# A change to a kernel

A Trainium2 kernel in Tile. Each change is traced through the code before it is run; then its result is given, and at the end why.

## The inputs

From the reference program:

~~~python
D_MODEL = 1024
BATCH = 1
SEQ = 1024
DEPTH = 1
PLE_DIM = 256
CONV_WIDTH = 512
CONV_GROUPS = 8
CONV_K = 3
N_HEADS = 8
N_KV_HEADS = 2
HEAD_DIM = 64
GROUP_SIZE = N_HEADS // N_KV_HEADS
ATTN_WIDTH = N_HEADS * HEAD_DIM
KV_WIDTH = N_KV_HEADS * HEAD_DIM
MIX_WIDTH = CONV_WIDTH + ATTN_WIDTH
N_BRANCH = 3
IN_COLS = 3 * CONV_WIDTH + ATTN_WIDTH + 2 * N_BRANCH * KV_WIDTH + N_BRANCH * N_HEADS
CMP_LEN = 32
CMP_STRIDE = 16
SEL_BLOCK = 64
N_SEL = 8
WINDOW = 512
Q_BLOCK = 128
D_FF = 2816
FFN_K = 3
ROPE_THETA = 10000.0
EPS = 1e-6
NEG = -1e30
SEL_FORCE = 1e4
kernel_name = 'hybrid_shortconv_nsa_convffn_ple'
_first_inputs = setup_inputs
_narrow_inputs = setup_inputs
~~~

The reference program's inputs, by name, type and shape:

~~~text
x: float32 [1, 1024, 1024]
p: float32 [1, 1, 1024, 256]
g_mix: float32 [1, 1024]
w_in: float32 [1, 1024, 2840]
w_conv_mix: float32 [1, 3, 512]
cmp_pe_k: float32 [1, 32, 64]
cmp_w1_k: float32 [1, 2048, 64]
cmp_w2_k: float32 [1, 64, 64]
cmp_pe_v: float32 [1, 32, 64]
cmp_w1_v: float32 [1, 2048, 64]
cmp_w2_v: float32 [1, 64, 64]
g_gn_conv: float32 [1, 512]
g_gn_attn: float32 [1, 512]
w_out: float32 [1, 1024, 1024]
g_ffn: float32 [1, 1024]
w_up: float32 [1, 1024, 5632]
w_ffn_conv: float32 [1, 3, 5632]
w_down: float32 [1, 2816, 1024]
g_ple: float32 [1, 1024]
w_ple_gate: float32 [1, 1024, 1024]
w_ple_proj: float32 [1, 256, 1024]
g_final: float32 [1024]
~~~

## The kernel

This version passes the check below. Parts that the changes do not touch are left out, as marked.

~~~python
import math
from contextlib import ExitStack
import numpy as np
import concourse.bass as bass
import concourse.tile as tile
from concourse import mybir
from concourse._compat import with_exitstack
F32 = mybir.dt.float32
F32R = mybir.dt.float32r
I32 = mybir.dt.int32
AF = mybir.ActivationFunctionType
ALU = mybir.AluOpType
AX = mybir.AxisListType
P = 128
S = 1024
D = 1024
KC = D // P
CW = 512
NH = 8
HD = 64
NG = 2
DFF = 2816
NF = DFF // P
NI = S // P
NEG = -1e30
EPS = 1e-6
SCALE = HD ** -0.5
GS = 2
V_MIX, V_FFN, V_PLE, V_FIN, V_GNC, V_GNA, V_CONV, V_FCONV = 0, 8, 16, 24, 32, 36, 40, 52
NV = 52 + 3 * 2 * NF
@with_exitstack
def hybrid_layer(ctx: ExitStack, tc: tile.TileContext, xT, pT, w_in, w_vg, w_out, w_up, w_down,
# ... lines 33 to 35 left out
    const = ctx.enter_context(tc.tile_pool(name="const", bufs=1))
    small = ctx.enter_context(tc.tile_pool(name="small", bufs=2))
    pages = ctx.enter_context(tc.tile_pool(name="pages", bufs=1))
    psum = ctx.enter_context(tc.tile_pool(name="psum", bufs=1, space=bass.MemoryType.PSUM))
    dram = ctx.enter_context(tc.tile_pool(name="dram", bufs=1, space=bass.MemoryType.DRAM))
    mix, wstack = ExitStack(), ExitStack()
    mixp = mix.enter_context(tc.tile_pool(name="mix", bufs=1, side="right"))
    wpools = [wstack.enter_context(tc.tile_pool(name="weights", bufs=1))]
    def page(shape, name, dt=F32):
        return pages.tile(shape, dt, tag="pg", name=name, bufs=NPAGE)
    def wpage(shape, name, dt=F32):
        return wpools[-1].tile(shape, dt, tag="wt", name=name, bufs=NWT)
    def bank(name):
        return psum.tile([P, 512], F32, tag="pb", name=name, bufs=NPB)
    def sbank(name):
        return psum.tile([P, 512], F32, tag="sb", name=name, bufs=8 - NPB)
    def pair(name):
        return [sbank(f"{name}_0"), bank(f"{name}_1")]
    def f32(ap):
        return ap.bitcast(F32)
    def hs(hf):
        return slice(hf * 512, hf * 512 + 512)
    vec = const.tile([P, NV], F32, name="vec")
    load(vec, vecs)
    ident = const.tile([P, P], F32, name="ident")
    same = const.tile([P, P], F32, name="same")
    ones = const.tile([P, 2], F32, name="ones")
    nc.vector.memset(ones, 1.0)
    zero = const.tile([P, 1], F32, name="zero")
    nc.vector.memset(zero, 0.0)
    eps = const.tile([P, 1], F32, name="eps")
    nc.vector.memset(eps, EPS)
    warm = const.tile([P, 1], F32, name="warm")
    nc.scalar.activation(warm, zero, AF.Copy)
    def col(k):
        return vec[:, k:k + 1]
    lo_of = ["dve"]
    def split(x, hi, lo, hi_eng="act", lo_eng=None):
        if hi_eng == "act":
            nc.scalar.activation(hi, x, AF.Copy)
        else:
            nc.vector.tensor_copy(hi, x)
        (nc.gpsimd if (lo_eng or lo_of[0]) == "pool" else nc.vector).tensor_sub(lo, x, f32(hi))
    def split_gain(x, g, hi, lo):
        nc.scalar.activation(hi, x, AF.Copy, scale=g)
        nc.vector.scalar_tensor_tensor(lo, x, g, f32(hi), op0=ALU.mult, op1=ALU.subtract)
    opool = []
    order, src_of, raw_of, parts_of, got, sent = [], {}, {}, {}, [0], [0]
    hold = {"out00", "up0"}
    with_raw = {}
    def plan(key, src, n):
        order.append(key)
        src_of[key] = (src, n)
    def fetch(upto):
        while got[0] < min(upto, len(order)) and order[got[0]] not in hold:
            key = order[got[0]]
            got[0] += 1
            src, n = src_of[key]
            if key.startswith("out"):
                raw = opool[0].tile([P, n], F32, tag="or", name=f"{key}_r", bufs=2)
            else:
                raw = wpools[-1].tile([P, n], F32, tag="wr", name=f"{key}_r", bufs=NWR)
            load(raw, src)
            raw_of[key] = raw
    def send(upto):
        fetch(upto)
        while sent[0] < min(upto, got[0]):
# ... lines 103 to 106 left out
            if key.startswith("out"):
                hi, lo = (opool[0].tile([P, n], F32R, tag="ot", name=f"{key}_{u}", bufs=4) for u in "hl")
            else:
                hi = wpage([P, n], f"{key}_h", F32R)
                lo = wpage([P, n], f"{key}_l", F32R)
            split(raw, hi, lo, lo_eng="pool" if key[:2] in POOLK else None)
            parts_of[key] = (hi, lo)
            if key in with_raw:
                with_raw[key](raw)
    def weights(key, width=P, ahead=None):
        send(order.index(key) + 1 + (AHEAD if ahead is None else ahead))
        hi, lo = parts_of.pop(key)
        n = src_of[key][1] // width
        return [[t[:, k * width:(k + 1) * width] for k in range(n)] for t in (hi, lo)]
    def mm3(ps, wh, wl, mh, ml, start, stop):
        nc.tensor.matmul(ps, wh, mh, start=start, stop=False)
        nc.tensor.matmul(ps, wh, ml, start=False, stop=False)
        nc.tensor.matmul(ps, wl, mh, start=False, stop=stop)
    def proj(w, mov, ps_of, halves=(0, 1)):
        wh, wl = w
        mh, ml = mov
        n = len(wh)
        for hf in halves:
            for k in range(n):
                mm3(ps_of(hf), wh[k], wl[k], mh[k][:, hs(hf)], ml[k][:, hs(hf)], k == 0, k == n - 1)
    def both(ps):
        return lambda hf: ps[hf]
    def each(fn, out_, ps, *more):
        for hf in range(2):
            fn(out_[:, hs(hf)], ps[hf], *[m[:, hs(hf)] for m in more])
    def sumsq(acc, x, first, name, eng=None):
        if first:
            nc.scalar.activation(acc, x, AF.Square)
        else:
            sq = page([P, x.shape[-1]], name + "sq")
            nc.scalar.activation(sq, x, AF.Square)
            (eng or nc.vector).tensor_add(acc, acc, sq)
    def rsqrt(ms, n, name, eng=None):
        v = eng or nc.vector
        f = ms.shape[-1]
        if name not in NEWTON:
            rs = small.tile([P, 32], F32, tag="rr", name=name + "rr", bufs=1)[:, 0:f]
            nc.scalar.activation(rs, ms, AF.Sqrt, bias=eps, scale=1.0 / n)
            nc.vector.reciprocal(rs, rs)
            return rs
        bits = small.tile([P, 32], I32, tag="nb", name=name + "nb", bufs=1)[:, 0:f]
        x, y = (small.tile([P, 32], F32, tag="n" + u, name=name + "n" + u, bufs=1)[:, 0:f] for u in "xy")
        t = bits.bitcast(F32)
        v.tensor_scalar(x, ms, 1.0 / n, EPS, op0=ALU.mult, op1=ALU.add)
        v.tensor_scalar(bits, x.bitcast(I32), 1, None, op0=ALU.logical_shift_right)
        v.tensor_scalar(y.bitcast(I32), bits, -1.0, float(0x5F3759DF), op0=ALU.mult, op1=ALU.add)
        for _ in range(3):
            v.tensor_mul(t, y, y)
            v.scalar_tensor_tensor(t, t, -0.5, x, op0=ALU.mult, op1=ALU.mult)
            v.scalar_tensor_tensor(y, t, 1.5, y, op0=ALU.add, op1=ALU.mult)
        return y
    def rstd_steps(res, accs, n, name, room=page, also=None):
# ... lines 164 to 166 left out
        for q, acc in enumerate(accs):
            tr = page([P, t], f"{name}tr{q}")
            nc.vector.transpose(tr, acc)
            red = page([P, f], name + "red1") if q else small.tile([P, 32], F32, tag="red", name=name + "red", bufs=1)
            nc.vector.tensor_reduce(red[:, 0:f], tr.rearrange("p (f b) -> p f b", b=32), axis=AX.X, op=ALU.add)
            reds.append(red)
        yield
        ps = bank(name + "s")
# ... lines 175 to 177 left out
        rb = room([P, t], name + "rb")
        nc.vector.transpose(rb, rs.unsqueeze(2).to_broadcast([P, f, 32]))
        res.append(rb)
        if also:
            also(rs)
        yield
    def rstd_rows(accs, n, name, also=None):
        res = []
        for _ in rstd_steps(res, accs, n, name, page, also):
            pass
        return res[0]
    def plan_in(t):
        plan(f"in{t}", w_in[t], KC * P)
# ... lines 191 to 196 left out
    for a in range(0, KC, 3):
        n = min(3, KC - a) * 280
        plan(f"vg{a}", w_vg[:, a * 280:a * 280 + n], n)
    for j in range(4):
        for t in (16 + j, 8 + j, 12 + j):
            plan_in(t)
    for part in range(2):
        for c in range(KC):
            plan(f"out{part}{c}", w_out[c][:, part * 512:part * 512 + 512], 512)
    groups = [list(range(a, min(a + GS, NF))) for a in range(0, NF, GS)]
    for n in range(len(groups) + 1):
        if n < len(groups):
# ... lines 209 to 225 left out
    for t in range(2):
        raw = wpools[-1].tile([P, KC * P], F32, tag="wr", name=f"in{t}_r", bufs=NWR)
        first.append((raw, wpage([P, KC * P], f"in{t}_h", F32R), wpage([P, KC * P], f"in{t}_l", F32R)))
        parts_of[f"in{t}"] = first[t][1:]
    got[0] = sent[0] = 2
    cut = (slice(0, 2 * P), slice(2 * P, KC * P))
    def first_load(t, u):
        load(first[t][0][:, cut[u]], w_in[t][:, cut[u]])
    def first_split(t, u):
        split(*[v[:, cut[u]] for v in first[t]], hi_eng=HE[u])
    first_load(0, 0)
    load(xts[0][:, hs(0)], xT[0][:, hs(0)])
    load(xts[0][:, hs(1)], xT[0][:, hs(1)])
    if not ORD:
        first_load(1, 0)
    load(xts[1], xT[1])
# ... lines 242 to 249 left out
    for k in range(KC):
# ... lines 251 to 254 left out
        if k == 0:
# ... lines 256 to 258 left out
            first_split(1, 0)
        else:
            split_gain(xts[k], col(V_MIX + k), h_, l_)
        if k == 1:
            first_split(0, 1)
            first_split(1, 1)
    for k in range(KC):
        sumsq(xacc, xts[k], k == 0, f"x{k}", nc.gpsimd if k in XPOOL else nc.vector)
    xm = (xh, xl)
    cosr = page([P, S], "cosr")
# ... lines 269 to 274 left out
        for (wh, wl), ps in ((wa, pa), (wb, pb)):
            for hf in range(2):
                mm3(ps[hf], wh[k], wl[k], xh[k][:, hs(hf)], xl[k][:, hs(hf)], k == 0, k == KC - 1)
    rstd = const.tile([P, NI], F32, name="rstd")
    def columns(rs):
        for g in range(4):
            sl = slice(32 * g, 32 * g + 32)
            nc.scalar.activation(rstd[sl], rs[sl, g::4], AF.Copy)
    rb = rstd_rows([xacc], D, "x", columns)
    nc.vector.tensor_mul(cosr, cosr, rb)
    nc.gpsimd.tensor_mul(sinr, sinr, rb)
    def rope_pair(pa, pb, name):
        o1, o2, m1, m2 = (page([P, S], name + q) for q in ("o1", "o2", "m1", "m2"))
        each(nc.vector.tensor_mul, o1, pa, cosr)
        each(nc.vector.tensor_mul, o2, pa, sinr)
        each(nc.vector.tensor_mul, m1, pb, sinr)
        each(nc.vector.tensor_mul, m2, pb, cosr)
        nc.vector.tensor_sub(o1, o1, m1)
        nc.vector.tensor_add(o2, o2, m2)
        h1, l1, h2, l2 = (page([P, S], name + q, F32R) for q in ("h1", "l1", "h2", "l2"))
        split(o1, h1, l1, lo_eng="pool")
        split(o2, h2, l2, lo_eng="pool")
        return [h1, h2, l1, l2]
    ks = [page([P, S], f"ks{g}", F32R) for g in range(NG)]
    kw = [mixp.tile([P, NI, 192], F32R, name=f"kw{g}") for g in range(NG)]
    comps = rope_pair(pa, pb, "k")
    for q, o in enumerate(comps):
        for g in range(NG):
            load(f32(ks[g])[32 * q:32 * q + 32, :], f32(o)[32 * g:32 * g + 32, :])
            load(f32(kw[g])[32 * q:32 * q + 32, :, 0:P],
                 f32(o)[64 + 32 * g:96 + 32 * g, :].rearrange("p (i q) -> p i q", q=P))
    LP = S + 16
    cmp_stack = ExitStack()
    cmpp = cmp_stack.enter_context(tc.tile_pool(name="cmpp", bufs=1, side="right"))
    ckb = cmpp.tile([P, 2, 64], F32, name="ckb")
    load(ckb, rope_c)
    vc = mixp.tile([64, NG, HD], F32, name="vc")
    def cmp_proj(kind):
        n = "kv"[kind] + "cmp"
        pk = pair(n)
        proj(weights(f"in{2 + kind}"), xm, both(pk))
        kv = page([P, S], n + "kv")
        each(nc.vector.tensor_mul, kv, pk, rb)
        kh = page([P, S], n + "kh", F32R)
        kl = page([P, S], n + "kl", F32R)
        split(kv, kh, kl)
        return kh, kl
    def pe_part(kind):
        n = "kv"[kind] + "cmp"
        pe = cmpp.tile([P, 16], F32, name=n + "pe")
        load(pe, c_pe[kind])
        w1s[kind] = cmpp.tile([P, HD], F32, name=n + "w1s")
        def run(raw):
            w1p = page([P, 16, HD], n + "w1p")
            nc.vector.tensor_mul(w1p, raw.rearrange("p (q d) -> p q d", d=HD), pe.unsqueeze(2).to_broadcast([P, 16, HD]))
            nc.vector.tensor_reduce(w1s[kind], w1p.rearrange("p q d -> p d q"), axis=AX.X, op=ALU.add)
        with_raw[f"c1{kind}"] = run
    w1s = [None, None]
    pe_part(0)
    pe_part(1)
    def stack(kind, kh, kl):
        n = "kv"[kind] + "cmp"
        st = []
        for q, o in enumerate((kh, kl)):
            s = cmpp.tile([P, NG, LP], F32R, tag="kst", name=f"{n}st{q}", bufs=2)
            nc.vector.tensor_copy(s[:, :, S - 1:], zero.unsqueeze(2).to_broadcast([P, NG, LP - S + 1]))
            for g in range(NG):
                load(f32(s)[0:64, g, 0:S], f32(o)[64 * g:64 * g + 64, :])
                load(f32(s)[64:128, g, 0:S - 1], f32(o)[64 * g:64 * g + 64, 1:])
            st.append(s)
        return st
    def compress(kind, st):
        n = "kv"[kind] + "cmp"
        w1h, w1l = weights(f"c1{kind}", width=16 * HD)
        ph = bank(n + "h")
        for q in range(16):
# ... lines 351 to 355 left out
        bias = cmpp.tile([64, 1], F32, tag="b", name=n + "b")
        nc.vector.tensor_copy(bias, pbias[0:64, 0:1])
        hid = cmpp.tile([64, P], F32, tag="hid", name=n + "hid")
        nc.scalar.activation(hid, ph[0:64, 0:P], AF.Silu, bias=bias)
        hh = cmpp.tile([64, P], F32R, tag="hh", name=n + "hh")
        hl = cmpp.tile([64, P], F32R, tag="hl", name=n + "hl")
        split(hid, hh, hl, lo_eng="dve")
        w2 = cmpp.tile([64, 2 * P], F32, tag="w2", name=n + "w2")
        load(w2, c_w2[kind])
        w2h = cmpp.tile([64, 2 * P], F32R, tag="w2h", name=n + "w2h")
        w2l = cmpp.tile([64, 2 * P], F32R, tag="w2l", name=n + "w2l")
        split(w2, w2h, w2l, lo_eng="dve")
        po = bank(n + "o")
        if kind == 0:
# ... lines 370 to 372 left out
            ta = cmpp.tile([P, NG, 64], F32, name="kca")
            tb = ckb
            nc.vector.tensor_mul(ta, po[:, 0:P].rearrange("p (g c) -> p g c", g=NG),
                                 ckb[:, 0:1, :].to_broadcast([P, NG, 64]))
            nc.vector.tensor_mul(tb, po[:, P:2 * P].rearrange("p (g c) -> p g c", g=NG),
                                 ckb[:, 1:2, :].to_broadcast([P, NG, 64]))
            nc.vector.tensor_add(ta, ta, tb)
            kch = cmpp.tile([P, NG, 64], F32R, name="kch")
            kcl = cmpp.tile([P, NG, 64], F32R, name="kcl")
            split(ta, kch, kcl, lo_eng="dve")
            for g in range(NG):
                for o, r in ((kch, slice(0, 64)), (kcl, slice(64, 128))):
                    nc.scalar.activation(kw[g][r, :, P:192], f32(o)[r, g:g + 1, :].to_broadcast([64, NI, 64]),
                                         AF.Copy)
        else:
            for g in range(NG):
                mm3(po[0:64, g * 64:(g + 1) * 64], hh[:, g * 64:(g + 1) * 64], hl[:, g * 64:(g + 1) * 64],
                    w2h[:, 0:64], w2l[:, 0:64], True, True)
            nc.vector.tensor_copy(vc, po[0:64, 0:P].rearrange("p (g d) -> p g d", g=NG))
    qd = dram.tile([P, NG, 4, S], F32, name="qd")
    def queries(g, between=None):
        ps = []
        for q in range(2):
            t = pair(f"q{g}{q}")
            proj(weights(f"in{4 + 2 * g + q}"), xm, both(t))
            ps.append(t)
            if between and q == 0:
                between()
        parts = rope_pair(ps[0], ps[1], f"q{g}")
        send(sent[0] + 2)
        for q, o in enumerate(parts):
            load(qd[32 * q:32 * q + 32, g].rearrange("r a t -> a r t"), f32(o))
# ... lines 405 to 408 left out
    vst = stack(1, *vc_parts)
    queries(1, lambda: compress(1, vst))
    cmp_stack.close()
    halves = mix.enter_context(tc.tile_pool(name="halves", bufs=1, side="right"))
    def half(shape, name, dt=F32):
        return halves.tile(shape, dt, tag="hp", name=name, bufs=NHALF)
    vsw = [page([P, 4, 256], f"vsw{k}") for k in range(2)]
    gates = mixp.tile([P, NI, NH, 3], F32, name="gates")
# ... lines 417 to 421 left out
    for i in range(NI):
        sl = slice(i * P, (i + 1) * P)
        pv = bank(f"pv{i}")
        for k in range(KC):
            mm3(pv[:, 0:280], xh[k][:, sl], xl[k][:, sl], wvh[k], wvl[k], k == 0, k == KC - 1)
        nc.scalar.activation(vsw[i // 4][:, i % 4, :], pv[:, 0:256], AF.Copy, scale=rstd[:, i:i + 1])
        nc.scalar.activation(gates[:, i], pv[:, 256:280].rearrange("p (h b) -> p h b", b=3), AF.Sigmoid,
                             scale=rstd[:, i:i + 1])
    class Block:
        pass
    def q_load(i):
# ... lines 433 to 441 left out
        b.stat = mixp.tile([P, 11, NH], F32, bufs=2, tag="stat", name=f"stat{i}")
# ... lines 443 to 445 left out
    wm = mixp.tile([P, 640], F32, name="wm")
    load(wm, wmask)
    cm = mixp.tile([P, NI, 64], F32, name="cm")
    load(cm, cmask)
    c01 = mixp.tile([P, 64], F32, name="c01")
    load(c01, cones)
    tk = mixp.tile([P, 2, 4, 16], F32, name="tk")
    load(tk, topk)
    def bc(ap, n):
        return ap.unsqueeze(2).to_broadcast([P, ap.shape[1], n])
    def evac(out_, in_):
        nc.scalar.activation(out_, in_, AF.Copy)
    def score(b, ps, h, segs):
        for c0, n, k in segs:
            nc.tensor.matmul(ps[:, c0:c0 + n], b.qa[:, h, :], k, start=True, stop=False)
            nc.tensor.matmul(ps[:, c0:c0 + n], b.qb[:, h, :], k, start=False, stop=True)
    def factor(b, den, rec, branch, name):
        nc.vector.reciprocal(rec, den)
        cx = half([P, 4, NG, 64], f"{name}f{b.i}")
        for g in range(NG):
            nc.gpsimd.tensor_mul(cx[:, :, g, :], bc(rec[:, 4 * g:4 * g + 4], 64),
                                 bc(gates[:, b.i, 4 * g:4 * g + 4, branch], 64))
        return cx
    def nearest(b):
        i = b.i
        b.nw = nw = min(i + 1, 5)
        b.j0 = i + 1 - nw
        b.sc = mixp.tile([P, NH, 64], F32, bufs=2, tag="sc", name=f"sc{i}")
        b.pw = []
        b.rest = (nw - 1) * P if nw * P + 64 > 512 else 0
        n0 = (nw - 1) * P - b.rest
        n = n0 + P
        two = 2 if 2 * n + 128 <= 512 else 1
        for h in range(0, NH, two):
            ps = sbank(f"wl{i}_{h}")
            for k in range(two):
                g = (h + k) // 4
                c = k * (n + 64)
                score(b, ps, h + k, ([(c, n0, kw[g][:, b.j0:i, 0:P])] if n0 else []) + [(c + n0, 192, kw[g][:, i, :])])
            for k in range(two):
                if i == seq[0]:
                    w = spare[(h + k) // 2][:, (h + k) % 2, :]
                else:
                    w = probs.tile([P, 640], F32, tag="pw", name=f"pw{i}_{h + k}", bufs=NPW)
                c = k * (n + 64)
                acc = b.M_T if b.rest else b.M_W
                nc.vector.tensor_tensor_reduce(out=w[:, b.rest:b.rest + n], in0=ps[:, c:c + n], in1=wm[:, 640 - n:],
                                               op0=ALU.add, op1=ALU.min, scale=-SCALE, scalar=3e38,
                                               accum_out=acc[:, h + k:h + k + 1])
                b.pw.append(w)
                if not b.rest:
                    soft(b, h + k)
            v = ps[:, 0:two * (n + 64)].rearrange("p (k c) -> p k c", k=two)[:, :, n:]
            nc.vector.tensor_add(b.sc[:, h:h + two, :], v, cm[:, i:i + 1, :].to_broadcast([P, two, 64]))
            yield
    def soft(b, h):
        w = b.pw[h]
        nc.scalar.activation(w[:, :b.nw * P], w[:, :b.nw * P], AF.Exp, bias=b.M_W[:, h:h + 1], scale=-1.0,
                             accum_out=b.D_W[:, h:h + 1])
    def choose(b):
        i, sc = b.i, b.sc
        nc.vector.tensor_reduce(b.M_C, sc, axis=AX.X, op=ALU.max)
        yield
        nc.gpsimd.tensor_sub(sc, sc, bc(b.M_C, 64))
        yield
        nc.scalar.activation(sc, sc, AF.Exp, scale=SCALE)
        if i == 0:
            nc.vector.tensor_mul(sc, sc, c01[:, None, :].to_broadcast([P, NH, 64]))
        yield
        nc.vector.tensor_reduce(b.D_C, sc, axis=AX.X, op=ALU.add)
        if i == 0:
            nc.vector.tensor_scalar(b.D_C, b.D_C, 1e-30, None, op0=ALU.max)
        nc.vector.reciprocal(b.R_C, b.D_C)
        yield
        nc.gpsimd.tensor_mul(sc, sc, bc(b.R_C, 64))
        b.bias = None
        yield
        if i >= 4:
            imp = mixp.tile([P, NG, 64], F32, bufs=2, tag="imp", name=f"imp{i}")
            nc.vector.tensor_reduce(imp, sc.rearrange("p (g a) c -> p g c a", g=NG), axis=AX.X, op=ALU.add)
            s3 = mixp.tile([P, NG, 16], F32, bufs=2, tag="s3", name=f"s3{i}")
            iv = imp.rearrange("p g (n u) -> p g n u", u=4)
            nc.vector.tensor_reduce(s3, iv[:, :, :, 0:3], axis=AX.X, op=ALU.add)
            nc.vector.scalar_tensor_tensor(s3, iv[:, :, :, 3], 0.5, s3, op0=ALU.mult, op1=ALU.add)
            nc.vector.scalar_tensor_tensor(s3[:, :, 1:], iv[:, :, 0:15, 3], 0.5, s3[:, :, 1:], op0=ALU.mult,
                                           op1=ALU.add)
            nc.vector.tensor_mul(s3, s3, tk[:, 0, i - 4:i - 3, :].to_broadcast([P, NG, 16]))
            nc.vector.tensor_add(s3, s3, tk[:, 1, i - 4:i - 3, :].to_broadcast([P, NG, 16]))
            bias = b.bias = mixp.tile([P, NG, 16], F32, bufs=2, tag="selb", name=f"selb{i}")
            for g in range(NG):
                m8 = mixp.tile([P, 8], F32, bufs=2, tag="m8", name=f"m8{i}{g}")
                nc.vector.max(m8, s3[:, g, :])
                nc.vector.match_replace(out=bias[:, g, :], in_to_replace=m8, in_values=s3[:, g, :], imm_value=-3e38)
            nc.vector.tensor_scalar(bias, bias, -3e38, NEG, op0=ALU.not_equal, op1=ALU.mult)
        nc.gpsimd.tensor_mul(sc, sc, bc(gates[:, i, :, 0], 64))
        yield
    def window(b):
        i = b.i
        n = b.rest
        late = []
        for h in range(NH):
            if n:
                ps = sbank(f"w{i}_{h}")
                score(b, ps, h, [(0, n, kw[h // 4][:, b.j0:i, 0:P])])
                nc.vector.tensor_tensor_reduce(out=b.pw[h][:, :n], in0=ps[:, :n], in1=wm[:, 512 - n:512],
                                               op0=ALU.add, op1=ALU.min, scale=-SCALE, scalar=b.M_T[:, h:h + 1],
                                               accum_out=b.M_W[:, h:h + 1])
                late.append(h)
                if len(late) > LAGW:
                    soft(b, late.pop(0))
            yield
        for h in late:
            soft(b, h)
        b.cw = factor(b, b.D_W, b.C_W, 2, "w")
        yield
    def selected(b):
        i = b.i
        nk = (i + 1) * P
        b.ps = []
        if i > 4 and MK:
            mk = page([P, NG, nk - 512], f"mk{i}")
            nc.gpsimd.tensor_copy(mk[:, :, 0:nk - 640].rearrange("p g (n k) -> p g n k", k=64),
                                  b.bias[:, :, 8:2 * i].unsqueeze(3).to_broadcast([P, NG, 2 * i - 8, 64]))
            nc.gpsimd.tensor_copy(mk[:, :, nk - 640:], wm[:, None, 512:640].to_broadcast([P, NG, P]))
        def soft(h):
            w = b.ps[h]
            nc.scalar.activation(w[:, :nk], w[:, :nk], AF.Exp, bias=b.M_S[:, h:h + 1], scale=-1.0,
                                 accum_out=b.D_S[:, h:h + 1])
        for h in range(NH):
            g = h // 4
            w = page([P, S], f"ps{i}_{h}") if i >= 4 or i == seq[0] else probs.tile([P, 640], F32, tag="pw", name=f"ps{i}_{h}", bufs=NPW)
            m = [3e38, 0.0]
            n0 = i * P
            def part(c0, c1, in_, add, view):
                done = c1 == nk
                acc = (b.M_S if done else b.M_T if m[1] % 2 == 0 else b.M_U)[:, h:h + 1]
                nc.vector.tensor_tensor_reduce(out=view(w[:, c0:c1]), in0=view(in_), in1=add, op0=ALU.add, op1=ALU.min,
                                               scale=-SCALE, scalar=m[0], accum_out=acc)
                m[0] = acc
                m[1] += 1
            for c0 in range(0, nk, 512):
                c1 = min(c0 + 512, nk)
                ps = sbank(f"s{i}_{h}_{c0}")
                score(b, ps, h, [(0, c1 - c0, ks[g][:, c0:c1])])
                if b.bias is None:
                    part(c0, c1, ps[:, 0:c1 - c0], wm[:, 640 - nk:], lambda t: t)
                    continue
                if i > 4 and MK and c0:
                    part(c0, c1, ps[:, 0:c1 - c0], mk[:, g, :], lambda t: t)
                    continue
                e = min(c1, n0)
                if e > c0:
                    part(c0, e, ps[:, 0:e - c0], bc(b.bias[:, g, c0 // 64:e // 64], 64),
                         lambda t: t.rearrange("p (n k) -> p n k", k=64))
                if c1 > e:
                    part(e, c1, ps[:, e - c0:c1 - c0], wm[:, 512:640], lambda t: t)
            b.ps.append(w)
            if h >= LAGS:
                soft(h - LAGS)
            yield
        for h in range(NH - LAGS, NH):
            soft(h)
        b.cs = factor(b, b.D_S, b.C_S, 1, "s")
        yield
    def block_out(b, probs, nblk, vals, name):
        py = b.py = bank(f"{name}y{b.i}")
        todo = []
        def product():
            n, pts = todo.pop(0)
            for g in range(NG):
                nc.tensor.matmul(py[64 * g:64 * g + 64, :], vals(n, g), pts[g], start=n == 0, stop=n == nblk - 1)
        for n in range(nblk):
            pts = []
            for g in range(NG):
# ... lines 620 to 622 left out
                st = half([P, 512], f"{name}{b.i}p{n}{g}")
                (nc.vector.tensor_copy if (2 * n + g) % 8 in EV else evac)(st, pt)
                pts.append(st)
            todo.append((n, pts))
# ... lines 627 to 631 left out
    def scaled(b, py, c, name):
        cb = bank(f"{name}c{b.i}")
        for a in range(4):
            nc.tensor.transpose(cb[:, a * P:(a + 1) * P], c[:, a].rearrange("p g d -> p (g d)"), ident)
        cs = half([P, 512], f"{name}s{b.i}")
        evac(cs, cb)
        nc.vector.tensor_mul(cs, py, cs)
        return cs
    def values(b):
        i, j0 = b.i, b.j0
        yield from block_out(b, b.pw, b.nw,
                             lambda n, g: vsw[(j0 + n) // 4][:, (j0 + n) % 4, P + 64 * g:P + 64 * g + 64], "w")
        pw = b.py
        cts = []
        for g in range(NG):
# ... lines 647 to 652 left out
        yield
        b.y = scaled(b, pw, b.cw, "w")
        py = bank(f"cy{i}")
        for g in range(NG):
# ... lines 657 to 659 left out
    def finish(b):
        yield from block_out(b, b.ps, b.i + 1, lambda n, g: vsw[n // 4][:, n % 4, 64 * g:64 * g + 64], "s")
        ys = scaled(b, b.py, b.cs, "s")
        for a in range(4):
            sl = slice(a * P, (a + 1) * P)
            nc.gpsimd.tensor_add(ya[a][:, b.tok], b.y[:, sl], ys[:, sl])
        yield
    def merge(*gens):
        todo = sorted((lo + (hi - lo) * k / n, q, gen) for q, (gen, n, lo, hi) in enumerate(gens) for k in range(n))
        for _, _, gen in todo:
            next(gen, None)
        for gen, *_ in gens:
            for _ in gen:
                pass
    def conv_out():
        for c in range(KC):
# ... lines 676 to 678 left out
            for hf in range(2):
                po = bank(f"oc{c}{hf}")
                proj(w, (ch, cl), lambda _: po, (hf,))
                v = half([P, 512], f"ov{c}{hf}")
                nc.vector.tensor_mul(v, po, crb[:, hs(hf)])
                nc.gpsimd.tensor_add(t[:, hs(hf)], v, t[:, hs(hf)])
                if hf == 0:
                    yield
            hx.append(t)
            yield
    def some(gen, n):
        for _ in range(n):
            next(gen, None)
            yield
    rb2 = page([P, S], "rb2")
    nc.gpsimd.tensor_mul(rb2, rb, rb)
    yc = []
    cacc = page([P, S], "cacc")
    for j in range(4):
        pc = pair(f"cc{j}")
        proj(weights(f"in{16 + j}"), xm, both(pc))
        c1 = page([P, S], f"c1{j}")
        each(nc.vector.tensor_mul, c1, pc, rb2)
        px = pair(f"cx{j}")
        proj(weights(f"in{8 + j}"), xm, both(px))
        z = page([P, S + 2], f"z{j}")
        nc.vector.memset(z[:, 0:2], 0.0)
        each(nc.vector.tensor_mul, z[:, 2:], px, c1)
        y = page([P, S], f"yc{j}")
        nc.vector.tensor_scalar(y, z[:, 0:S], col(V_CONV + 3 * j), None, op0=ALU.mult)
        nc.vector.scalar_tensor_tensor(y, z[:, 1:S + 1], col(V_CONV + 3 * j + 1), y, op0=ALU.mult, op1=ALU.add)
        nc.vector.scalar_tensor_tensor(y, z[:, 2:S + 2], col(V_CONV + 3 * j + 2), y, op0=ALU.mult, op1=ALU.add)
        nc.gpsimd.tensor_mul(y, y, rb)
        if j == JQ:
            cur = q_load(seq[0])
        if j == 3:
            send(len(order[:order.index("in15") + 1]))
            spare = [wpage([P, 2, 512], f"spare{k}") for k in range(4)]
            for gen in (nearest(cur), choose(cur), window(cur)):
                for _ in gen:
                    pass
        pb = [bank(f"cb{j}_{u}") for u in range(2)] if j in CB else pair(f"cb{j}")
        proj(weights(f"in{12 + j}"), xm, both(pb))
        each(nc.vector.tensor_mul, y, pb, y)
        yc.append(y)
        sumsq(cacc, y, j == 0, f"yc{j}", nc.gpsimd)
    wstack.close()
    pstack = ExitStack()
    opool.append(ctx.enter_context(tc.tile_pool(name="outw", bufs=1)))
    probs = pstack.enter_context(tc.tile_pool(name="probs", bufs=1))
    ya = [page([P, S], f"ya{a}") for a in range(4)]
    hx, ah, al = [], [], []
    fill = conv_out()
    for n, i in enumerate(seq):
        nxt = q_load(seq[n + 1]) if n + 1 < NI else None
        if i == 2:
            ch = [page([P, S], f"ych{k}", F32R) for k in range(4)]
            cl = [page([P, S], f"ycl{k}", F32R) for k in range(4)]
            for k in range(4):
                split_gain(yc[k], col(V_GNC + k), ch[k], cl[k])
            hold.discard("out00")
        more = FILL.get(i, (0, 0))
        merge((selected(cur), 9, 0, 1), (values(cur), min(i + 1, 5) + 3, 0, 1), (some(fill, more[0]), more[0], 0, 1))
        if i == CN:
            crb = rstd_rows([cacc], CW, "cn")
        gens = [(finish(cur), i + 3, 0, 1), (some(fill, more[1]), more[1], 0, 1)]
        if nxt:
            gens = [(nearest(nxt), 4 if nxt.i > 2 else 8, 0, R1), (choose(nxt), 6, R1, R2), (window(nxt), 9, R1, R3)] + gens
        merge(*gens)
        cur = nxt
    for _ in fill:
        pass
    aacc = page([P, S], "aacc")
    for a in range(4):
        ah.append(page([P, S], f"yah{a}", F32R))
        al.append(page([P, S], f"yal{a}", F32R))
        split_gain(ya[a], col(V_GNA + a), ah[a], al[a])
        sumsq(aacc, ya[a], a == 0, f"ya{a}", nc.gpsimd if a in APOOL else None)
    pstack.close()
    mix.close()
    ffn = ctx.enter_context(tc.tile_pool(name="ffn", bufs=1))
    wpools.append(ctx.enter_context(tc.tile_pool(name="weights2", bufs=1)))
    hold.clear()
    h, nh, nl = [], [], []
    facc = page([P, S], "facc")
    for c in range(KC):
        hc = ffn.tile([P, S], F32, name=f"h{c}")
# ... lines 766 to 770 left out
        for hf, po in enumerate(pos):
            nc.vector.tensor_mul(hc[:, hs(hf)], po, arb[:, hs(hf)])
            (nc.gpsimd if hf in HPOOL else nc.vector).tensor_add(hc[:, hs(hf)], hc[:, hs(hf)], hx[c][:, hs(hf)])
        h.append(hc)
        a, b = page([P, S], f"nh{c}", F32R), page([P, S], f"nl{c}", F32R)
        split_gain(hc, col(V_FFN + c), a, b)
        nh.append(a)
        nl.append(b)
        sumsq(facc, hc, c == 0, f"f{c}", nc.gpsimd if c in FPOOL else None)
    lo_of[0] = "pool"
    frb = []
    acts = {}
    def up(j):
        uv = []
        for part in range(2):
            t = 2 * j + part
            pu = pair(f"u{t}")
            proj(weights(f"up{t}"), (nh, nl), both(pu))
            if not frb:
                frb.append(rstd_rows([facc], D, "fn"))
            xe = page([P, S + 2], f"xe{t}")
# ... lines 792 to 795 left out
            nc.vector.tensor_scalar(u, xe[:, 0:S], col(tap), None, op0=ALU.mult)
            nc.vector.scalar_tensor_tensor(u, xe[:, 1:S + 1], col(tap + 1), u, op0=ALU.mult, op1=ALU.add)
            nc.vector.scalar_tensor_tensor(u, xe[:, 2:S + 2], col(tap + 2), u, op0=ALU.mult, op1=ALU.add)
            uv.append(u)
        nc.scalar.activation(uv[0], uv[0], AF.Silu)
        nc.gpsimd.tensor_mul(uv[1], uv[0], uv[1])
        a = page([P, S], f"ah{j}", F32R)
        b = page([P, S], f"al{j}", F32R)
        split(uv[1], a, b, lo_eng="dve")
        acts[j] = (a, b)
    def down(js, after=None):
        ws = [weights(f"down{j}") for j in js]
        for c in range(KC):
            for hf in range(2):
                pd = bank(f"d{js[0]}_{c}{hf}")
                for (wh, wl), j in zip(ws, js):
                    mm3(pd, wh[c], wl[c], acts[j][0][:, hs(hf)], acts[j][1][:, hs(hf)], j == js[0], j == js[-1])
                nc.vector.tensor_add(h[c][:, hs(hf)], pd, h[c][:, hs(hf)])
            if after:
                after(c)
# ... lines 816 to 821 left out
    for k in range(2):
        raw = wpools[-1].tile([P, S], F32, tag="wr", name=f"ptr{k}", bufs=NWR)
# ... lines 824 to 830 left out
    for q in range(2):
        raw = wpools[-1].tile([P, 8 * P], F32, tag="wr", name=f"ppr{q}", bufs=NWR)
# ... lines 833 to 841 left out
    def to_gate(c):
        a, b = page([P, S], f"gh{c}", F32R), page([P, S], f"gl{c}", F32R)
        split_gain(h[c], col(V_PLE + c), a, b)
        gh.append(a)
        gl.append(b)
        sumsq(gacc, h[c], c == 0, f"g{c}", nc.gpsimd if c < NPOOL else None)
    down(groups[-1], to_gate)
    lo_of[0] = "dve"
# ... lines 850 to 853 left out
    def final(acc):
        res = []
        yield from rstd_steps(res, [acc], D, "on")
        for k in range(KC):
            o = h[k][:, 0:LAST]
            if k in POOLF:
                nc.gpsimd.tensor_mul(o, o, res[0])
            else:
                nc.vector.scalar_tensor_tensor(o, o, col(V_FIN + k), res[0], op0=ALU.mult, op1=ALU.mult)
            load(out[k], o)
            yield
    grb, hT = [], {}
    acc = page([P, LAST], "oacc")
    for c in range(KC):
        ws = (wpp[c], weights(f"pg{c}"))
        for u, sl in enumerate((slice(0, 512), slice(512, LAST))):
# ... lines 870 to 873 left out
            for ps, (wh, wl), (mh, ml) in ((pp, ws[0], (pth, ptl)), (pg, ws[1], (gh, gl))):
                for k in range(len(wh)):
                    mm3(ps, wh[k], wl[k], mh[k][:, sl], ml[k][:, sl], k == 0, k == len(wh) - 1)
            if not grb:
                grb.append(rstd_rows([gacc], D, "gn", columns))
            sg = page([P, n], "sg" + name)
# ... lines 880 to 885 left out
        if c in POOLF:
            nc.scalar.activation(o, o, AF.Copy, scale=col(V_FIN + c))
        if c in TURN:
            i = late[TURN.index(c)]
# ... lines 890 to 897 left out
    load(gfin, g_fin)
    nxt = list(NXT)
    def more():
        for _ in range(nxt.pop(0) if nxt else 0):
            next(done, None)
    gt, yt, ot = ({i: page([P, D], f"{n}{i}") for i in late} for n in ("gt", "yt", "ot"))
    sqs = small.tile([P, 2 * 4], F32, tag="sqs", name="sqs", bufs=1)
    pieces = {(i, q): [(q * 512, 512)] for i in late for q in range(2)}
    pieces[late[-1], 1] = [(512 + a, 512 // ENDS) for a in range(0, 512, 512 // ENDS)]
    def product(ps, i, mov, w, c0, n, ks, k0, k1):
        for k in ks:
            wh, wl = w(k, c0, n)
            mm3(ps, mov[0][k][:, toks[i]], mov[1][k][:, toks[i]], wh, wl, k == k0, k == k1)
    def w_proj(k, c0, n):
        q, c = c0 // 512, c0 % 512 // P
        return [t.rearrange("p (c k n) -> p k c n", k=2, n=P)[:, k, c:c + n // P, :] for t in wppt[q]]
    def w_gate(k, c0, n):
        o = (k % 2) * 512 + c0 % 512
        return [t[0][:, o:o + n] for t in wgt[c0 // 512, k // 2]]
    def gated(i, c0, n, pp, pg, last):
        cs = slice(c0, c0 + n)
        g, y = gt[i][:, cs], hT[i][:, cs]
        nc.scalar.activation(g, pg, AF.Sigmoid, scale=rstd[:, i:i + 1])
        if last:
            nc.scalar.activation(warm, g[:, 0:1], AF.Sqrt)
# ... lines 923 to 927 left out
        if (i, c0) in SQV:
            nc.vector.tensor_tensor_reduce(out=z, in0=y, in1=y, op0=ALU.mult, op1=ALU.add, scale=1.0, scalar=0.0,
                                           accum_out=sq[:, u:u + 1])
        else:
            nc.scalar.activation(z, y, AF.Square, accum_out=sq[:, u:u + 1])
        (nc.gpsimd if (i, c0) in YP else nc.vector).tensor_mul(y, y, gfin[:, cs])
        return u + 1
    def norm(i, n, m):
        sq = sqs[:, 4 * (i - late[0]):4 * (i - late[0]) + 4]
        rs = small.tile([P, 1], F32, tag="osum", name=f"osum{i}", bufs=1)
        nc.vector.tensor_reduce(rs, sq[:, 0:n], axis=AX.X, op=ALU.add)
        rs = rsqrt(rs, D, f"o{i}")
        a, b = slice(0, m), slice(m, D)
        nc.vector.tensor_scalar(ot[i][:, a], hT[i][:, a], rs, None, op0=ALU.mult)
        load(out2[:, i - late[0], a], ot[i][:, a])
        nc.scalar.activation(ot[i][:, b], hT[i][:, b], AF.Copy, scale=rs)
        load(out2[:, i - late[0], b], ot[i][:, b])
    wgt, used = {}, {}
# ... lines 946 to 959 left out
    for i in late:
        for c0, n in pieces[i, 1]:
            pp, pg = sbank(f"pl{i}{c0}")[:, 0:n], bank(f"gl{i}{c0}")[:, 0:n]
            product(pp, i, (pth, ptl), w_proj, c0, n, range(2), 0, 1)
            product(pg, i, (gh, gl), w_gate, c0, n, range(KC), 0, KC - 1)
            used[i] = gated(i, c0, n, pp, pg, (i, c0, n) == (late[-1], *pieces[i, 1][-1]))
            more()
            if i in EARLY and c0 + n == D:
                norm(i, used[i], SPL[i == late[-1]])
    for i in late:
        if i not in EARLY:
            norm(i, used[i], SPL[i == late[-1]])
    for _ in done:
        pass
LAST = 768
OUT2 = (P, (S - LAST) // P, D)
ORD = 0
XPOOL = ()
NPOOL = 6
FPOOL = (1, 3, 5)
MK = 1
JQ = 2
CB = (3,)
CN = 4
NXT = (1, 1, 1, 1, 1, 1, 2, 3)
POOLK = ('up',)
APOOL = ()
HPOOL = ()
HE = ("dve", "act")
POOLF = (0, 1, 2, 4, 5, 6)
TURN = (2, 4)
ENDS = 2
SPL = (512, 512)
YP = ((7, 512), (7, 768))
EARLY = (6,)
NEWTON = ("cn", "o6")
SQV = ((7, 768),)
LAGS, LAGW = 1, 1
EV = (1, 4)
R1, R2, R3 = 0.3, 0.8, 0.8
FILL = {2: (1, 2), 1: (2, 3), 0: (3, 3)}
NPB, NPAGE, NWR, NWT, NPW, NHALF, AHEAD = 4, 29, 2, 8, 14, 8, 3
_NAMES = ["xT", "pT", "w_in", "w_vg", "w_out", "w_up", "w_down", "w_pg", "w_pt", "w_pp", "g_fin", "c_w1", "c_pe", "c_w2",
          "vecs", "rope", "rope_c", "wmask", "cmask", "cones", "topk", "eye"]
def _tables():
    f = np.float32
    inv = (f(10000.0) ** (-np.arange(0, HD, 2, dtype=f) / f(HD))).astype(f)
    pos = np.arange(S, dtype=f)
    ang = pos[None, :] * inv[:, None]
    rope = np.stack([np.tile(np.cos(ang), (4, 1)), np.tile(np.sin(ang), (4, 1))]).astype(f)
    cend = np.arange(64, dtype=f) * f(16) + f(31)
    ac = cend[None, :] * np.concatenate([inv, inv])[:, None]
    sign = np.where(np.arange(HD) < 32, -1.0, 1.0).astype(f)[:, None]
    rope_c = np.tile(np.stack([np.cos(ac), np.sin(ac) * sign], axis=1), (2, 1, 1)).astype(f)
    q = np.arange(P)[:, None]
    k = np.arange(P)[None, :]
    wm = np.zeros((P, 640), f)
    wm[:, 0:P] = np.where(k > q, 0.0, NEG)
    wm[:, 512:] = np.where(k <= q, 0.0, NEG)
    t = np.arange(S).reshape(NI, P)
    c = np.arange(64)
    ok = (c[None, None, :] * 16 + 31 <= t[:, :, None]) & (c < 63)
    cm = np.where(ok, 0.0, NEG).astype(f).transpose(1, 0, 2)
    cones = ok[0].astype(f)
    n = np.arange(16)
    tt = t[4:, :, None]
    valid = n * 64 <= tt
    cur = tt // 64
    forced = (n == 0) | (n == cur) | (n == cur - 1)
    add = np.where(valid, np.where(forced, 1e4, 0.0), NEG)
    topk = np.stack([valid.astype(f), add.astype(f)]).transpose(2, 0, 1, 3)
    return {"rope": rope, "rope_c": rope_c, "wmask": wm, "cmask": cm, "cones": cones, "topk": topk,
            "eye": np.stack([np.eye(P, dtype=f), np.tile(np.eye(32, dtype=f), (4, 4))])}
def _layout(x, p, g_mix, w_in, w_conv_mix, cmp_pe_k, cmp_w1_k, cmp_w2_k, cmp_pe_v, cmp_w1_v, cmp_w2_v,
# ... lines 1034 to 1039 left out
    def tiles(w, cols):
        nk = w.shape[0] // P
        w = w[:, cols].reshape(nk, P, len(cols) // P, P)
        return w.transpose(2, 1, 0, 3).reshape(-1, P, nk * P)
    wi = a(w_in)[0]
    q0 = 3 * CW
# ... lines 1046 to 1072 left out
    o["g_fin"] = np.tile(a(g_final)[None, :], (P, 1))
# ... lines 1074 to 1083 left out
    def pv(v):
        return a(v).reshape(-1, P).T
# ... lines 1086 to 1091 left out
def kernel(**inputs):
# ... lines 1093 to 1097 left out
    for name in _NAMES:
        v = np.ascontiguousarray(o[name])
        arrays[f"in_{name}_dram"] = v
        args.append(nc.dram_tensor(f"in_{name}_dram", v.shape, mybir.dt.from_np(v.dtype), kind="ExternalInput").ap())
    for k, shape in enumerate(((KC, P, LAST), (P, (S - LAST) // P, D))):
        args.append(nc.dram_tensor(f"out_{k}_dram", shape, F32, kind="ExternalOutput").ap())
# ... lines 1104 to 1106 left out
    got = np.empty((S, KC, P), np.float32)
# ... lines 1108 to 1111 left out
~~~

## The check

Each version is built for the chip and then run in the instruction-level simulator with its race detector on. The run must end, and the outputs must be finite and agree with the reference within bounds. A version can fail by a data race, a semaphore race, a deadlock, NaN or inf, wrong values, a read of memory that it has not written, or a refusal by the build. The simulator fills memory that was never written with NaN and refuses most reads of bytes that still belong to an earlier tile. Tile gives a tile its slot at its first write; tiles of one tag take their slots in the order in which the code first writes them, while other ready work may be reordered; a deadlock over slots is found when the kernel is built.

## Change 1, to the kernel above

~~~diff
--- before.py
+++ after.py
@@ -472,16 +472,22 @@
         b.j0 = i + 1 - nw
         b.sc = mixp.tile([P, NH, 64], F32, bufs=2, tag="sc", name=f"sc{i}")
         b.pw = []
-        b.rest = (nw - 1) * P if nw * P + 64 > 512 else 0
-        n0 = (nw - 1) * P - b.rest
-        n = n0 + P
+        gap = i in GAP
+        b.w0 = 640 - nw * P
+        b.rest = (nw - 1 - gap) * P if nw * P + 64 > 512 else 0
+        n0 = 0 if gap else (nw - 1) * P - b.rest
+        n = n0 + P + gap * P
         two = 2 if 2 * n + 128 <= 512 else 1
         for h in range(0, NH, two):
             ps = sbank(f"wl{i}_{h}")
             for k in range(two):
                 g = (h + k) // 4
                 c = k * (n + 64)
-                score(b, ps, h + k, ([(c, n0, kw[g][:, b.j0:i, 0:P])] if n0 else []) + [(c + n0, 192, kw[g][:, i, :])])
+                if gap:
+                    score(b, ps, h, [(0, 320, kw[g].rearrange("p i c -> p (i c)")[:, 192 * (i - 1):192 * i + P])])
+                else:
+                    score(b, ps, h + k,
+                          ([(c, n0, kw[g][:, b.j0:i, 0:P])] if n0 else []) + [(c + n0, 192, kw[g][:, i, :])])
             for k in range(two):
                 if i == seq[0]:
                     w = spare[(h + k) // 2][:, (h + k) % 2, :]
@@ -489,13 +495,19 @@
                     w = probs.tile([P, 640], F32, tag="pw", name=f"pw{i}_{h + k}", bufs=NPW)
                 c = k * (n + 64)
                 acc = b.M_T if b.rest else b.M_W
-                nc.vector.tensor_tensor_reduce(out=w[:, b.rest:b.rest + n], in0=ps[:, c:c + n], in1=wm[:, 640 - n:],
-                                               op0=ALU.add, op1=ALU.min, scale=-SCALE, scalar=3e38,
+                o, m, a = w[:, b.rest:b.rest + n], wm[:, 640 - n:], ps[:, c:c + n]
+                if gap:
+                    o, m = (t.rearrange("p (u k) -> p u k", k=P) for t in (o, m))
+                    a = ps[:, 0:384].rearrange("p (u k) -> p u k", k=192)[:, :, 0:P]
+                nc.vector.tensor_tensor_reduce(out=o, in0=a, in1=m, op0=ALU.add, op1=ALU.min, scale=-SCALE, scalar=3e38,
                                                accum_out=acc[:, h + k:h + k + 1])
                 b.pw.append(w)
                 if not b.rest:
                     soft(b, h + k)
-            v = ps[:, 0:two * (n + 64)].rearrange("p (k c) -> p k c", k=two)[:, :, n:]
+            if gap:
+                v = ps[:, None, P:192]
+            else:
+                v = ps[:, 0:two * (n + 64)].rearrange("p (k c) -> p k c", k=two)[:, :, n:]
             nc.vector.tensor_add(b.sc[:, h:h + two, :], v, cm[:, i:i + 1, :].to_broadcast([P, two, 64]))
             yield
     def soft(b, h):
@@ -546,8 +558,8 @@
         for h in range(NH):
             if n:
                 ps = sbank(f"w{i}_{h}")
-                score(b, ps, h, [(0, n, kw[h // 4][:, b.j0:i, 0:P])])
-                nc.vector.tensor_tensor_reduce(out=b.pw[h][:, :n], in0=ps[:, :n], in1=wm[:, 512 - n:512],
+                score(b, ps, h, [(0, n, kw[h // 4][:, b.j0:b.j0 + n // P, 0:P])])
+                nc.vector.tensor_tensor_reduce(out=b.pw[h][:, :n], in0=ps[:, :n], in1=wm[:, b.w0:b.w0 + n],
                                                op0=ALU.add, op1=ALU.min, scale=-SCALE, scalar=b.M_T[:, h:h + 1],
                                                accum_out=b.M_W[:, h:h + 1])
                 late.append(h)
@@ -562,11 +574,13 @@
         i = b.i
         nk = (i + 1) * P
         b.ps = []
-        if i > 4 and MK:
-            mk = page([P, NG, nk - 512], f"mk{i}")
-            nc.gpsimd.tensor_copy(mk[:, :, 0:nk - 640].rearrange("p g (n k) -> p g n k", k=64),
-                                  b.bias[:, :, 8:2 * i].unsqueeze(3).to_broadcast([P, NG, 2 * i - 8, 64]))
-            nc.gpsimd.tensor_copy(mk[:, :, nk - 640:], wm[:, None, 512:640].to_broadcast([P, NG, P]))
+        cut = CUT.get(i, 512)
+        own = i * P
+        if own > cut:
+            mk = page([P, NG, nk - cut], f"mk{i}")
+            nc.gpsimd.tensor_copy(mk[:, :, 0:own - cut].rearrange("p g (n k) -> p g n k", k=64),
+                                  b.bias[:, :, cut // 64:2 * i].unsqueeze(3).to_broadcast([P, NG, 2 * i - cut // 64, 64]))
+            nc.gpsimd.tensor_copy(mk[:, :, own - cut:], wm[:, None, 512:640].to_broadcast([P, NG, P]))
         def soft(h):
             w = b.ps[h]
             nc.scalar.activation(w[:, :nk], w[:, :nk], AF.Exp, bias=b.M_S[:, h:h + 1], scale=-1.0,
@@ -575,7 +589,6 @@
             g = h // 4
             w = page([P, S], f"ps{i}_{h}") if i >= 4 or i == seq[0] else probs.tile([P, 640], F32, tag="pw", name=f"ps{i}_{h}", bufs=NPW)
             m = [3e38, 0.0]
-            n0 = i * P
             def part(c0, c1, in_, add, view):
                 done = c1 == nk
                 acc = (b.M_S if done else b.M_T if m[1] % 2 == 0 else b.M_U)[:, h:h + 1]
@@ -583,22 +596,18 @@
                                                scale=-SCALE, scalar=m[0], accum_out=acc)
                 m[0] = acc
                 m[1] += 1
-            for c0 in range(0, nk, 512):
-                c1 = min(c0 + 512, nk)
+            for c0, c1 in [(0, min(cut, nk))] + ([(cut, nk)] if nk > cut else []):
                 ps = sbank(f"s{i}_{h}_{c0}")
                 score(b, ps, h, [(0, c1 - c0, ks[g][:, c0:c1])])
                 if b.bias is None:
                     part(c0, c1, ps[:, 0:c1 - c0], wm[:, 640 - nk:], lambda t: t)
-                    continue
-                if i > 4 and MK and c0:
+                elif c0 and own > cut:
                     part(c0, c1, ps[:, 0:c1 - c0], mk[:, g, :], lambda t: t)
-                    continue
-                e = min(c1, n0)
-                if e > c0:
-                    part(c0, e, ps[:, 0:e - c0], bc(b.bias[:, g, c0 // 64:e // 64], 64),
+                elif c0:
+                    part(c0, c1, ps[:, 0:c1 - c0], wm[:, 512:640], lambda t: t)
+                else:
+                    part(0, cut, ps[:, 0:cut], bc(b.bias[:, g, 0:cut // 64], 64),
                          lambda t: t.rearrange("p (n k) -> p n k", k=64))
-                if c1 > e:
-                    part(e, c1, ps[:, e - c0:c1 - c0], wm[:, 512:640], lambda t: t)
             b.ps.append(w)
             if h >= LAGS:
                 soft(h - LAGS)
@@ -743,7 +752,7 @@
             crb = rstd_rows([cacc], CW, "cn")
         gens = [(finish(cur), i + 3, 0, 1), (some(fill, more[1]), more[1], 0, 1)]
         if nxt:
-            gens = [(nearest(nxt), 4 if nxt.i > 2 else 8, 0, R1), (choose(nxt), 6, R1, R2), (window(nxt), 9, R1, R3)] + gens
+            gens = [(nearest(nxt), 4 if nxt.i > 2 and nxt.i not in GAP else 8, 0, R1), (choose(nxt), 6, R1, R2), (window(nxt), 9, R1, R3)] + gens
         merge(*gens)
         cur = nxt
     for _ in fill:
@@ -977,7 +986,6 @@
 XPOOL = ()
 NPOOL = 6
 FPOOL = (1, 3, 5)
-MK = 1
 JQ = 2
 CB = (3,)
 CN = 4
@@ -994,11 +1002,13 @@
 EARLY = (6,)
 NEWTON = ("cn", "o6")
 SQV = ((7, 768),)
+GAP = (1, 4, 5)
+CUT = {4: 384}
 LAGS, LAGW = 1, 1
 EV = (1, 4)
 R1, R2, R3 = 0.3, 0.8, 0.8
 FILL = {2: (1, 2), 1: (2, 3), 0: (3, 3)}
-NPB, NPAGE, NWR, NWT, NPW, NHALF, AHEAD = 4, 29, 2, 8, 14, 8, 3
+NPB, NPAGE, NWR, NWT, NPW, NHALF, AHEAD = 4, 29, 2, 8, 13, 8, 3
 _NAMES = ["xT", "pT", "w_in", "w_vg", "w_out", "w_up", "w_down", "w_pg", "w_pt", "w_pp", "g_fin", "c_w1", "c_pe", "c_w2",
           "vecs", "rope", "rope_c", "wmask", "cmask", "cones", "topk", "eye"]
 def _tables():
~~~

### Trace

1. Hunks in diff order.
   - `nearest`, sizes: new `gap`, `b.w0`, `b.rest`, `n0`, `n`; one `sb` bank per head when `gap`, scored over 320 flattened columns of `kw[g]`.
   - `nearest`, reduce: operands of `tensor_tensor_reduce` become three-dimensional when `gap`; the compressed score view `v` moves to columns 128:192.
   - `window`: key blocks `b.j0:b.j0 + n // P`, mask columns `b.w0:b.w0 + n`.
   - `selected`, mask page: `cut`, `own`; block 4 now takes an `mk4` page, tag `pg`.
   - `selected`, segments: `(0, cut)` and `(cut, nk)`; the old `e`/`n0` split is removed.
   - `merge`: the step count of `nearest` is 8 for blocks in `GAP`.
   - Constants: `MK` removed, `GAP = (1, 4, 5)`, `CUT = {4: 384}`, `NPW` 14 to 13 (tag `pw`).

2. `nearest`, i=1. `nw`=2, `j0`=0, 2*128+64=320, so `rest`=0; `n0`=0; `n`=0+128+128=256; 2*256+128=640 is over 512, so `two`=1. The score slice is `192*0 : 192+128`, which is 320 columns: block 0 keys, block 0 compressed columns, block 1 keys. Output `ps[:, 0:320]` is 1280 bytes, inside one 2 KiB bank.
   - i=4: `nw`=5, `j0`=0, `rest`=(5-1-1)*128=384, `n`=256, slice 576:896, blocks 3 and 4.
   - i=5: `j0`=1, `rest`=384, slice 768:1088, blocks 4 and 5. `kw[g]` has 8*192=1536 columns, so nothing leaves the tile.

3. Are the compressed columns of block i-1 the right ones? Before, the score used those of block i. They are written by `nc.scalar.activation(kw[g][r, :, P:192], f32(o)[r, g:g + 1, :].to_broadcast([64, NI, 64])`, which puts the same 64 columns into all eight blocks. Values and writer are the same for i-1 as for i, and `compress(0, ...)` belongs to the phase before the gate projection.

4. The reduce. `a = ps[:, 0:384]` viewed as u=2, k=192, cut to `0:P`, reads columns 0:128 and 192:320. All were written by the two matmuls; 320:384 is excluded by the cut. `o` and `m` are [P, 2, 128]. For i=4, `w[:, 384:640]` holds blocks 3 and 4 and `wm[:, 384:640]` is zero then causal. For i=1, `w[:, 0:256]` meets the same mask. Is this operand set legal? Only `ps` is in PSUM, while `w` and `wm` are in SBUF; the Trainium skill's PSUM page allows VectorE one tensor input from PSUM, and its reads only need element alignment. `v = ps[:, None, P:192]` is [P, 1, 64], matching `b.sc[:, h:h+1, :]` and `cm` broadcast to [P, 1, 64].

5. `score(b, ps, h, ...)` drops `+ k`; with `two`=1, k is 0 only. `g = (h + k) // 4` agrees. Could `two` be 2 under `gap`? `n` is always 256 there, so no.

6. `window`. i=4: `n`=384, `kw[..., 0:3]`, mask `wm[:, 0:384]`: the oldest block gets the k>q mask, the next two zero. i=5: blocks 1:4, `w0`=0, the same mask. i=3: `rest`=384, `w0`=640-512=128, blocks 0:3, mask 128:512, identical to the former `512 - n`. i=6, 7: `rest`=512, `w0`=0, mask 0:512, blocks `j0:j0+4`. Columns 0:384 from here and 384:640 from `nearest` cover the 640 that `soft` exponentiates for i=4. The running minimum goes M_T into M_W as `scalar=b.M_T`. For i=1, `rest`=0 selects M_W directly and `soft` runs in `nearest` over `nw*P`=256 columns, all written.

7. `selected`, i=4: `cut`=384, `own`=512, `mk` is [P, 2, 256]. First copy: `0:128` viewed n=2, k=64; source `b.bias[:, :, 6:8]`, broadcast size 8-6=2. Second: columns 128:256 from `wm[:, None, 512:640]`. Both copies are SBUF to SBUF on GpSimd.
   - i=5: width 256, bias 8:10, count 2. i=7: width 512, `own-cut`=384, bias 8:14, count 6.
   - Blocks below 4 have `own` at most 384 against 512, so no page is taken and their `None` bias is never indexed.

8. Segments. i=4: (0,384) takes the final branch with bias 0:6 giving 384 columns and accumulates to M_T; (384,640) takes `mk[:, g, :]`, 256 columns, `done` true, result M_S seeded by M_T. i=5..7: (0,512) then (512,nk) with widths 256, 384, 512, each within one bank. i=3 and lower: one segment, `b.bias is None`, mask `wm[:, 640 - nk:]`. Every column up to `nk` is written once. Does removing `n0` leave a user? The only users, the `e` lines, go as well. The local `cut` hides the outer tuple of slices only inside `selected`; `first_load` keeps its own.

9. Pages. Does `mk4` overfill 29 slots? The printed holders around `selected(4)` are `ks` 2, `vsw` 2, `yc` 4, `cacc` 1, `ya` 4, `ps4` 8, `mk4` 1: 22. The `ych`/`ycl` eight come only at i=2, and `crb`, needed by `conv_out`, is made at `CN`=4. Whether `q_load` takes pages is left out, but blocks 5 to 7 already hold an `mk` page with the same eight `ps` pages.

10. `pw` with 13 slots. The definition of `seq` is left out; `spare` is 512 wide and the `FILL` keys end at 2, 1, 0, which fits a first block of at most 3 and a tail 2, 1, 0. While `selected(2)` runs, eight `pw2` tiles are live and `ps2_h` take the rest. Merge positions: `selected` at k/9, `values` at k/6 with three blocks at 0, 1/6, 1/3. The last `pw2` transposes come just after `ps2_3`, when 8+4=12 tiles are named. `ps2_5` and later wait on work written before them.

11. Block 2 to 1: eight `ps2` live, `nearest(1)` at 0, .0375, ... .2625 asks for eight more; 13-8=5, so `pw1_5` waits, while the last `ps2` block is read by `finish(2)` at .4. This reaches forward in code order. Is it a cycle? With 14 slots `pw1_6` waits in the same way, but that alone does not settle 13. The transposes of `finish(2)` need the `ps2` tiles, a PSUM target and `half` tiles. The `half` tile of `factor` for block 1 comes at .3+8*.5/9=.744, after those of block n=2. Blocked heads 5, 6, 7 hold three of four `sb` banks, leaving one even if the left-out lines of `block_out` drew on that tag. `window(1)` takes no bank as `rest`=0. No edge leads from the transposes back to `pw1_5`.

12. Block 1 to 0: `nearest(0)` pairs heads; slots run out at `pw0_5`, holding two `sb` banks (`wl0_4`, `wl0_6`). `finish(1)` has its second block at .25 and the `half` of `factor` is again at .744. `selected(1)` releases earlier still: `values(1)` steps at 0 and .2, 8+2 tiles. The transitions into blocks 4 to 7 use pages for `ps`, so eight `pw` tiles suffice once `values` has run.

13. Orders and space. All eight `nearest` steps of a gap block are placed before `R1`=.3, where `choose` and `window` start. The old count 4 would have left half to the merge tail, and the hunk avoids that. `probs` shrinks by 2560 bytes per partition; no pool grows. Added GpSimd copies for block 4 stay partition for partition, so the skill's warning about a Pool instruction reading another core's partitions does not apply.

14. Weighing. Masks, widths and key blocks agree for each block, and each new read has a writer. The riskiest spots are the 320-column read across the compressed columns, closed by the `NI` broadcast in `compress`, and the forward wait on `pw`, closed by the .4 against .744 positions, with a small remainder in the left-out `block_out` and `seq` lines. The forecast is a pass.

Verdict before the run: it passes the check (chance of passing: 85 in 100).

### Result

The version passed the check.

## Why change 1 passed

A near version was refused by the build:

~~~text
AssertionError: matmul output free dimension mismatch: expected 384 (rhs free dimension), but got 256
  line 1117, in kernel: hybrid_layer(tc, *args)
  line 729, in hybrid_layer: for _ in gen:
  line 560, in window: score(b, ps, h, [(0, n, kw[h // 4][:, b.j0:i, 0:P])])
  line 460, in score: nc.tensor.matmul(ps[:, c0:c0 + n], b.qa[:, h, :], k, start=True, stop=False)
~~~

From that version to this one (the hunks that bear on the fault; 4 others are left out):

~~~diff
--- before.py
+++ after.py
@@ -474,4 +474,5 @@
         b.pw = []
         gap = i in GAP
+        b.w0 = 640 - nw * P
         b.rest = (nw - 1 - gap) * P if nw * P + 64 > 512 else 0
         n0 = 0 if gap else (nw - 1) * P - b.rest
@@ -558,6 +559,6 @@
             if n:
                 ps = sbank(f"w{i}_{h}")
-                score(b, ps, h, [(0, n, kw[h // 4][:, b.j0:i, 0:P])])
-                nc.vector.tensor_tensor_reduce(out=b.pw[h][:, :n], in0=ps[:, :n], in1=wm[:, 512 - n:512],
+                score(b, ps, h, [(0, n, kw[h // 4][:, b.j0:b.j0 + n // P, 0:P])])
+                nc.vector.tensor_tensor_reduce(out=b.pw[h][:, :n], in0=ps[:, :n], in1=wm[:, b.w0:b.w0 + n],
                                                op0=ALU.add, op1=ALU.min, scale=-SCALE, scalar=b.M_T[:, h:h + 1],
                                                accum_out=b.M_W[:, h:h + 1])
@@ -1006,10 +1003,11 @@
 NEWTON = ("cn", "o6")
 SQV = ((7, 768),)
-GAP = (1, 3, 4, 5, 6, 7)
+GAP = (1, 4, 5)
+CUT = {4: 384}
 LAGS, LAGW = 1, 1
 EV = (1, 4)
 R1, R2, R3 = 0.3, 0.8, 0.8
 FILL = {2: (1, 2), 1: (2, 3), 0: (3, 3)}
-NPB, NPAGE, NWR, NWT, NPW, NHALF, AHEAD = 4, 29, 2, 8, 14, 8, 3
+NPB, NPAGE, NWR, NWT, NPW, NHALF, AHEAD = 4, 29, 2, 8, 13, 8, 3
 _NAMES = ["xT", "pT", "w_in", "w_vg", "w_out", "w_up", "w_down", "w_pg", "w_pt", "w_pp", "g_fin", "c_w1", "c_pe", "c_w2",
           "vecs", "rope", "rope_c", "wmask", "cmask", "cones", "topk", "eye"]
~~~

In a gap block whose `b.rest` is above 0 (not block 1, where it is 0 with or without the gap), `nearest` already scores block i-1, so `b.rest` is one block shorter and `window` must stop one block earlier. That is where the change could most easily have broken. The near version kept `kw[h // 4][:, b.j0:i, 0:P]` with `GAP = (1, 3, 4, 5, 6, 7)`. Its traceback is in the loop that runs `window(cur)` for `seq[0]`. Block 3 alone gives its numbers: `b.rest` = (4-1-1)*128 = 256, while blocks 0:3 hold 384 columns. The builder's rule, from the message, is that the output columns must equal the rhs columns.

The passing version removes 3 from `GAP`, but blocks 4 and 5 would still mismatch under the old slice: 384 output columns against four blocks, 512 (not run). `b.j0:b.j0 + n // P` gives three blocks, 384.

The mask is a second dependency that the message does not cover. The old `wm[:, 512 - n:512]` would take 128:512 for blocks 4 and 5 and skip the k > q mask of the oldest block (not run). `wm[:, b.w0:b.w0 + n]` with `b.w0` = 0 takes 0:384. Columns 384:640 come from `nearest`, so each of the 640 is written once and gets its own mask.

On a chip. No chip run of this version is shown, and a pass in the simulator leaves that open.

The trace in hindsight. The forecast was right. Step 6 decided it: it recounts key blocks and mask columns for blocks 3 to 7, the very pair of lines that differ from the near version. Steps 2 and 3 close the flattened 320-column read through the broadcast over `NI` blocks.

Steps 10 to 12 rested on left-out lines of `block_out` and on the order in `seq`. The pass settles that 13 `pw` slots build without a slot deadlock, and the traceback's 256 against 384 confirms that `seq[0]` is 3. The page count of step 9 left `q_load` open; the pass shows that 29 pages suffice with `mk4` added.

To carry over. When one key block moves from a later scoring pass to an earlier one, recompute for every block index the later pass's width, its key slice and its mask start: the builder compares width with slice, but a mask of the right width and the wrong start would still build.
